# A change to a kernel

A Trainium2 kernel in raw Bass. Each change is traced through the code before it is run; then its result is given, and at the end why.

## The inputs

From the reference program:

~~~python
D_MODEL = 2048
BATCH = 1
SEQ = 256
DEPTH = 2
HEAD_DIM = 128
ROPE_THETA = 10000.0
NORM_EPS = 1e-6
A_HEADS = 8
A_WIDTH = A_HEADS * HEAD_DIM
DIL_CONFIGS = ((128, 1), (512, 4), (2048, 16))
B_HEADS = 4
B_VDIM = 2 * HEAD_DIM
B_WIDTH = B_HEADS * B_VDIM
Q_BLOCK = 128
C_HEADS = D_MODEL // HEAD_DIM
C_WIDTH = C_HEADS * HEAD_DIM
MOBA_BLOCK = 256
MOBA_TOPK = 3
MOBA_Q_CHUNK = 16
AB_IN = 3 * A_WIDTH + 3 * B_WIDTH + (A_WIDTH + B_WIDTH)
C_IN = 4 * C_WIDTH
N_AB = (DEPTH + 1) // 2
N_C = DEPTH // 2
DEPTH_2 = 1
GRID_W = 64
CTX_LEN = 256
EPS = 1e-6
D_SGU = D_MODEL // 4
SGU_HEADS = 4
SGU_HD = D_SGU // SGU_HEADS
SGU_CHUNK = 128
D_MLSTM = D_MODEL // 2
MLSTM_HEADS = 4
MLSTM_HD = D_MLSTM // MLSTM_HEADS
MLSTM_CHUNK = 128
QK_CONV = 3
D_POOL = D_MODEL // 4
POOL_WINDOWS = (2, 4, 8, 16)
POOL_GC = D_POOL // len(POOL_WINDOWS)
N_GATES = 2 * 2 * MLSTM_HEADS
OFF_U = 0
OFF_V = OFF_U + D_SGU
OFF_P = OFF_V + D_SGU
OFF_Q = OFF_P + D_POOL
OFF_O = OFF_Q + D_MLSTM
def setup_inputs(seed=0):
    out = dict(first_inputs(seed))
    for name, value in second_inputs(seed + 1).items():
        if name != "x":
            out[name + "_2"] = value
    return out
def setup_inputs(seed=0):
    import zlib
    import numpy as np
    out = dict(_drawn_inputs(seed))
    spreads = {}
    factors = {'norm_ab': 3.896,
     'subln_ab': 7.206,
     'norm_c': 8.0,
     'final_norm': 2.671,
     'ctx_2': 4.337,
     'c_ctx_2': 4.682,
     'ada_b_2': 2.958,
     'norm_mix_2': 4.111,
     'norm_ffn_2': 19.4,
     'sgu_norm_2': 8.0,
     'sgu_b_2': 4.645,
     'mlstm_norm_2': 41.325,
     'pool_scale_2': 3.379,
     'qk_conv_2': 3.021}
    for name, (base, spread) in spreads.items():
        noise = np.random.default_rng([zlib.crc32(name.encode()), seed]).standard_normal(out[name].shape)
        drawn = base * np.exp(spread * noise) if base else spread * noise
        out[name] = __import__('jax').numpy.asarray(drawn.astype(out[name].dtype))
    for name, factor in factors.items():
        out[name] = (out[name] * factor).astype(out[name].dtype)
    return out
~~~

## The kernel

This version passes the check below. Parts that the changes do not touch are left out, as marked.

~~~python
import math
from contextlib import ExitStack
import numpy as np
import concourse.bass as bass
from concourse import mybir
F32, F32R, BF16 = mybir.dt.float32, mybir.dt.float32r, mybir.dt.bfloat16
I32, U32 = mybir.dt.int32, mybir.dt.uint32
ALU, ACT, AX = mybir.AluOpType, mybir.ActivationFunctionType, mybir.AxisListType
P = 128
S = 256
T = S // P
D = 2048
# ... lines 13 to 25 left out
PH, PK, NK = 8, 16, 128
RING = 6
BATCH = 32
DIL = ((128, 1), (512, 4), (2048, 16))
def shape_constants():
# ... lines 31 to 37 left out
    eye = np.eye(P, dtype=np.float32)
# ... lines 39 to 63 left out
def kernel_body(nc, A, out):
    ctx = ExitStack()
    with ctx:
        BASE = 16512
        H_AT = BASE
        X_AT = H_AT + 65536
        XT_AT = X_AT + 16384
        RAW_AT = XT_AT + 32768
        WS_AT = RAW_AT + 32768
        C_AT = WS_AT + 32768
        cursor = [C_AT]
        def at(name, shape, offset, dt=F32):
            return nc.alloc_sbuf_tensor_at(name, shape, dt, offset=offset)
        def const(name, shape, dt=F32):
            t = at(name, shape, cursor[0], dt)
            size = int(np.prod(shape[1:])) * (2 if dt == BF16 else 4)
# ... lines 80 to 82 left out
        def sem(name):
            return ctx.enter_context(nc.semaphore(name))
# ... lines 85 to 94 left out
        eye = const("eye_sb", [P, P])
# ... lines 96 to 153 left out
        rows_of = [{n: at(f"row_c_{n}", [MH, 2, S], RAW_AT + 16384 + i * 2048) for i, n in enumerate(("i", "f", "b", "m", "a_true", "nm_true", "wk", "wp"))}]
        rows_of[0]["th"] = at("row_c_th", [MH, 2, S], rot_at)
        rows = {n: at(f"row_{n}", [MH, 2, S], XT_AT + 16384 + i * 2048) for i, n in enumerate(("i", "f", "b", "m", "a_true", "nm_true", "wk", "wp"))}
        rows["th"] = at("row_th", [MH, 2, S], WS_AT + 12480)
        rows_of.append(rows)
        v_one = at("v_one", [P, T, MH, MD + 1], WS_AT)
        v_weighed = [at(f"v_weighed{i}", [P, MD + 1], WS_AT + 8256 + i * 1056) for i in range(2)]
        from_state = [at(f"from_state{i}", [P, MD + 1], WS_AT + 10368 + i * 1056) for i in range(2)]
        num = [at(f"num{i}", [P, MD + 1], WS_AT + 12480 + i * 1056) for i in range(2)]
        e_arg = [at(f"e_arg{i}", [P, P], WS_AT + 14592 + i * 512) for i in range(2)]
        p_t = [at(f"p_t{i}", [P, P], WS_AT + 15616 + i * 512) for i in range(2)]
        conv = [at(f"conv{i}", [P, S], WS_AT + 8256 + i * 1024) for i in range(2)]
# ... lines 166 to 168 left out
        sgu_w = at("sgu_w_sb", [P, 4, P], WS_AT + 10368)
        windows = at("windows_sb", [P, T, 4, S], WS_AT)
        pooled = [at(f"pooled{i}", [P, S], XT_AT + i * 1024) for i in range(4)]
        pool_w = at("pool_w_sb", [P, 4, P], XT_AT + 4096)
        pool_g = at("pool_g", [P, 512], XT_AT + 6144)
        sgu_g = at("sgu_g", [P, 512], rot_at)
        mlstm_g = at("mlstm_g", [P, 1024], WS_AT + 18432)
        square_v = at("square_v", [P, 512], conv_c_at)
        square_y = [at(f"square_y{i}", [P, MD], WS_AT + 26880 + i * 1024) for i in range(2)]
        full = at("full", [P, K, S], first_const)
        diag = at("diag", [P, T, P], rot_at)
        junk = at("junk", [P, T, N], WS_AT + 28672)
        parts = at("parts", [P, T, 3, D], H_AT + 40960, BF16)
        rest = at("rest", [P, 2, 512], RAW_AT + 24576)
        hf_rows = nc.dram_tensor("hf_rows", (3, S, D), BF16, kind="Internal").ap()
        x_rows = nc.dram_tensor("x_rows", (S, D), F32, kind="Internal").ap()
        key_s = [at(f"key_s{t}", [P, 16, NK], H_AT + 8192 + t * 8192) for t in range(T)]
        key_tail = at("key_tail", [P, 4, NK], XT_AT)
        key_late = at("key_late", [P, 4, NK], XT_AT + 24576)
        pq_t = [at(f"pq_t{i}", [P, T, 4, P], H_AT + 24576 + i * 4096) for i in range(2)]
        less = [at(f"less{t}", [P, 4, NK], o) for t, o in ((0, WS_AT + 16384), (1, XT_AT + 26624))]
        cand = [at(f"cand{t}", [P, PH, 64], o) for t, o in ((0, WS_AT + 18432), (1, XT_AT + 2048))]
# ... lines 191 to 208 stand in the diff
        gate_t = const("gate_t", [P, S])
        side_t = [const(f"side_t{i}", [P, S]) for i in range(2)]
        count128 = const("count128_sb", [P, P])
        one_row = const("one_row", [P, BATCH], BF16)
# ... lines 213 to 221 left out
        u_ring = at("u_ring", [P, 4, D], WS_AT)
        u_more = at("u_more", [P, 2, D], X_AT)
        placed_w = [at(f"placed_w{t}", [P, NK, P], o) for t, o in ((0, H_AT), (1, XT_AT))]
        v_raw = [at(f"v_raw{i}", [P, D], o) for i, o in enumerate((WS_AT + 16384, WS_AT + 24576, first_const, first_const + 8192))]
# ... lines 226 to 229 left out
        xe = [at(f"xe{t}", [P, D], XT_AT + t * 8192) for t in range(T)]
        last_w = at("last_w", [P, D], XT_AT + 16384)
# ... lines 232 to 235 left out
        bank = ctx.enter_context(nc.psum_tensor("bank", [P, 8, 512], F32))
        x_landed = [sem(f"x_landed{i}") for i in range(4)]
        eye_landed, c_landed, const_landed, aux_landed = (sem(n) for n in ("eye_landed", "c_landed", "const_landed", "aux_landed"))
        w_landed = [sem(f"w_landed{i}") for i in range(RAW)]
        out_stored = sem("out_stored")
        passed, passed_pool = sem("passed"), sem("passed_pool")
        raw_used = sem("raw_used")
        hi_ready = sem("hi_ready")
        chunk_multiplied = sem("chunk_multiplied")
        ada_landed = [sem(f"ada_landed{i}") for i in range(2)]
        ada_used = sem("ada_used")
        evacuated = sem("evacuated")
        norm_step, act_step = sem("norm_step"), sem("act_step")
        blocks_turned, hi_written, lo_written = sem("blocks_turned"), sem("hi_written"), sem("lo_written")
        second_ready = sem("second_ready")
        roped, qk_turned, qk_copied, scored, shifted = sem("roped"), sem("qk_turned"), sem("qk_copied"), sem("scored"), sem("shifted")
        exped, weighed, p_turned, p_copied, mixed, mix_taken = (sem(n) for n in ("exped", "weighed", "p_turned", "p_copied", "mixed", "mix_taken"))
        names = """silu_done acc_summed row_taken gates_multiplied ml_a ml_row ml_exp conv_turned convolved conv_silu conv_scaled
# ... lines 254 to 256 left out
            rings_free half_spread halves_read placed one_hot weights_taken indices_copied values_high values_split values_multiplied vw_high vw_low gelued wg_ready idx_ready mix_squared mix_varied mix_rooted z_weighed y_turned y_high y_low row_summed rows_cleared bias_row_landed row_multiplied x_scaled mod_ready gates_added decays_spread coefs_taken k_turned cols_taken y_ready last_added last_squared last_root last_rooted out_scaled sgu_landed gates_copied gates_turned u_gated pool_taken ml_stated sgu_w_landed windows_landed mlstm_g_landed"""
        (silu_done, acc_summed, row_taken, gates_multiplied, ml_a, ml_row, ml_exp, conv_turned, convolved, conv_silu, conv_scaled,
         upd_weighed, upd_multiplied, upd_taken, ml_weighted, ml_scored, ml_taken, ml_mixed, ml_exponent, ml_exped, ml_scaled,
         mix_ready, mix_multiplied, mix_scaled, mix_gelu, mix_square, out_root, out_square, full_ready, part_copied, part_rest, part_low,
         back_turned, hf_stored, pq_copied, pq_turned, keys_copied, keys_kept, keys_scored, gate_shifted, gate_exped, chosen, chosen_turned,
         rings_free, half_spread, halves_read, placed, one_hot, weights_taken, indices_copied, values_high, values_split, values_multiplied, vw_high, vw_low, gelued, wg_ready, idx_ready, mix_squared, mix_varied, mix_rooted, z_weighed, y_turned, y_high, y_low, row_summed, rows_cleared, bias_row_landed, row_multiplied, x_scaled, mod_ready, gates_added, decays_spread, coefs_taken, k_turned, cols_taken, y_ready, last_added, last_squared, last_root, last_rooted, out_scaled, sgu_landed, gates_copied, gates_turned, u_gated, pool_taken, ml_stated, sgu_w_landed, windows_landed, mlstm_g_landed) = (sem(n) for n in names.split())
# ... lines 263 to 268 stand in the diff
        plan = {}
        chunks = tiles = 0
# ... lines 271 to 283 left out
        def wide(ap, shape):
            return ap.broadcast_to(shape)
# ... lines 286 to 302 left out
        def take_h(act, g, n, s):
            act.wait_ge(chunk_multiplied, PRE + g["c0"] * KC + K * (n + 1))
            act.sem_inc(passed, 1)
# ... lines 306 to 308 left out
        def gemm_act(act, g, take=False):
            def tile(n, s, before=take):
                for kk in range(K):
# ... lines 312 to 317 left out
                    act.activation(w_hi[:, kk % WS, :], raw[:, q % RAW, kk % KC, :], ACT.Copy).then_inc(hi_ready, 1)
            tile(0, 0, False)
            pairs_then_rest(act, g["n"], tile, 1)
            if take:
                take_h(act, g, g["n"] - 1, (g["n"] - 1) % 2)
                if g["n"] % 2:
                    act.sem_inc(evacuated, 1)
# ... lines 325 to 338 left out
        def gemm_dve(dve, g, take=None):
# ... lines 340 to 342 left out
            def step(n, s, before=True):
# ... lines 344 to 445 left out
        def split_hi_act(act, g, s):
# ... lines 447 to 450 left out
            act.activation(w_hi[:, s % WS, :], raw[:, q % RAW, s % KC, :], ACT.Copy).then_inc(hi_ready, 1)
# ... lines 452 to 502 left out
        def modulate(dve, i, v, k, to, last=True):
# ... lines 504 to 506 left out
            if to < 2 and k == 0:
                done = dve.tensor_scalar(o, ada_ring[:, i % 2, :], c_col[:, v, 0:1], None, ALU.mult)
            else:
                done = dve.scalar_tensor_tensor(o, ada_ring[:, i % 2, :], c_col[:, v, k:k + 1], o, ALU.mult, ALU.add)
            if last:
                done.then_inc(ada_used, 1)
        GROUPS = {
            "ab": [dict(kind="difference", q=3072, k=4096, v=5120, z=7168), dict(kind="difference", q=3584, k=4608, v=5632, z=7680),
                   dict(kind="dilated", q=0, k=1024, v=2048, z=6144), dict(kind="dilated", q=512, k=1536, v=2560, z=6656)],
            "c": [dict(kind="causal", q=512 * i, k=2048 + 512 * i, v=4096 + 512 * i, z=6144 + 512 * i) for i in range(4)],
        }
        LAYER = {n: dict(name=n, groups=GROUPS[n], into=plan[n + "_in"], out=plan[n + "_out"], p0=8 * i) for i, n in enumerate(("ab", "c"))}
        COLUMNS = ("z", "q", "k", "v")
        NEGATIVE = {"dilated": dil_neg, "difference": cau_neg, "causal": cau_neg}
# ... lines 521 to 524 left out
        LEAD = 5
        def pair(L, p):
            g = L["groups"][p // 2]
            return dict(kind=g["kind"], n=L["p0"] + p, tile=L["into"]["t0"] + 4 * (p // 2),
                        **{c: g[c] + 256 * (p % 2) for c in COLUMNS})
# ... lines 530 to 538 stand in the diff
            if s < 32:
                return (s - 28) // 2, 14 + s % 2
            return s // 16, s % 16
        def layer_sp(sp, L):
            g = L["into"]
            w = weights[g["name"]].rearrange("(q k p) n -> q p k n", k=KC, p=P)
            for n in range(16):
                at_ = L["groups"][n // 4][COLUMNS[n % 4]]
# ... lines 547 to 700 left out
        def pairs_pe(pe, L, s):
            for p in range(8):
                b = begins(L, p)
# ... lines 704 to 707 left out
                if s == b + 10 + later(L, p):
                    turn_p_pe(pe, L, p)
                if s == b + 13 + later(L, p):
                    mix_pe(pe, L, p)
                if s == turns_y(L, p):
                    turn_y_pe(pe, L, p)
        def pairs_act(act, L, s):
            for p in range(8):
                b = begins(L, p) + LEAD
# ... lines 717 to 720 left out
                if s == b + 10 + later(L, p):
                    copy_p_act(act, L, p)
                if s == b + 15 and L["groups"][p // 2]["kind"] == "difference":
                    square_act(act, L, p)
                if s == b + 17 and L["groups"][p // 2]["kind"] == "difference":
                    root_act(act, p)
                if s == turns_y(L, p) + LEAD:
                    y_high_act(act, L, p)
        def pairs_dve(dve, L, s):
            for p in range(8):
                b = begins(L, p) + LEAD
# ... lines 732 to 737 left out
                    shift_dve(dve, L, p)
                if s == b + 7:
# ... lines 740 to 746 stand in the diff
        def rope_dve(dve, L, p, c):
            pr = pair(L, p)
            src = h[:, :, pr[c]:pr[c] + 256].rearrange("p t (h d) -> p t h d", h=2)
            r = rot[:, :, :].rearrange("p t (h d) -> p t h d", h=2)
            cos = wide(rope_cos[:, :, :].unsqueeze(2), [P, T, 2, HD])
            sin = wide(rope_sin[:, :, :].unsqueeze(2), [P, T, 2, HD])
# ... lines 753 to 760 left out
        def turn_qk_pe(pe, L, p):
# ... lines 762 to 766 left out
            for i, c in enumerate("qk"):
                for hh in range(2):
                    for t in range(T):
                        last = pe.transpose(bank[:, 4 + i, (hh * T + t) * P:(hh * T + t + 1) * P],
                                            h[:, t, pr[c] + hh * HD:pr[c] + (hh + 1) * HD], eye[:, :])
            last.then_inc(qk_turned, 1)
        def copy_qk_act(act, L, p):
            act.wait_ge(qk_turned, PRE + pair(L, p)["n"] + 1)
            for i in range(2):
                last = act.activation(qk_t[i][:, :, :].rearrange("p h n -> p (h n)"), bank[:, 4 + i, :], ACT.Copy)
# ... lines 777 to 870 left out
        def weigh_z_pool(pool, i):
            if LAYER["ab"]["groups"][i]["kind"] == "difference":
# ... lines 873 to 875 left out
                pool.tensor_tensor(z, z, wide(subln[:, :].unsqueeze(1).unsqueeze(1), [P, T, 2, 256]), ALU.mult).then_inc(z_weighed, 1)
# ... lines 877 to 905 left out
        def y_high_act(act, L, p):
            pr = pair(L, p)
            act.wait_ge(y_turned, pr["n"] + 1)
            act.activation(h_r[:, :, pr["q"]:pr["q"] + 256], bank[:, 4, :].rearrange("p (t n) -> p t n", t=T), ACT.Copy).then_inc(y_high, 1)
# ... lines 910 to 956 left out
        def take_row_act(act, i):
            act.wait_ge(row_multiplied, i + 1)
            act.activation(m_row[i][:, :].rearrange("p (c n) -> p c n", c=4), bank[:, 4:8, :], ACT.Copy).then_inc(row_taken, 1)
# ... lines 960 to 968 left out
        def block_high_act(act, v, g, scale, shift, high):
# ... lines 970 to 977 left out
            act.activation(group(high, g), xg[:, g % 2, :].rearrange("p (k n) -> p k n", k=4), ACT.Copy).then_inc(hi_written, 1)
# ... lines 979 to 996 left out
        def normalise_one_act(act, u, t, src, to):
            act.wait_ge(norm_step, PRE + 3 * u + 3)
            act.activation(to[:, t, :], src[:, t, :], ACT.Copy, scale=small[:, 6 + t:7 + t]).then_inc(second_ready, 1)
# ... lines 1000 to 1032 left out
        def ctx_gemm_pe(pe):
            g = plan["ctx"]
            for s in range(4 * K):
# ... lines 1036 to 1042 left out
                if s == 28:
                    pe.wait_ge(row_taken, 1)
# ... lines 1045 to 1048 left out
        def ctx_gemm_act(act):
            g = plan["ctx"]
            for s in range(4 * K):
# ... lines 1052 to 1069 left out
                if s == 28:
                    act.activation(wg_parts[:, :, 0:16], wg[:, :, :], ACT.Copy).then_inc(wg_ready, 1)
# ... lines 1072 to 1079 left out
        def ctx_gemm_dve(dve):
            g = plan["ctx"]
            for s in range(4 * K):
# ... lines 1083 to 1090 left out
                if s in (8, 10):
                    t = (s - 8) // 2
                    done = dve.scalar_tensor_tensor(x[:, t, :], x[:, t, :], small[:, 6 + t:7 + t], row_w[:, :], ALU.mult, ALU.mult)
                    if t:
                        done.then_inc(x_scaled, 1)
# ... lines 1096 to 1142 left out
        def lat_gemm_act(act):
# ... lines 1144 to 1181 left out
            act.sem_inc(evacuated, 1)
# ... lines 1183 to 1243 left out
        def gates_act(act, u):
            act.wait_ge(gates_multiplied, u + 1)
            act.activation(gates_raw[:, :], bank[0:32, 4, 0:S], ACT.Copy).then_inc(gates_copied, 1)
# ... lines 1247 to 1260 left out
        def ctx_conv_act(act, i):
# ... lines 1262 to 1265 left out
            act.activation(conv_c[i % 2][:, :], bank[:, 4 + i % 4, 0:S], ACT.Copy, scale=conv_w[:, 8 + i, 1:2]).then_inc(conv_scaled, 1)
# ... lines 1267 to 1275 left out
        def ctx_cols_pe(pe, g):
            t, half = g // 2, g % 2
# ... lines 1278 to 1281 left out
        def ctx_cols_act(act, g):
            t, half = g // 2, g % 2
            act.wait_ge(k_turned, g + 1)
            act.activation(h[:, t, CTX_K + half * N:CTX_K + (half + 1) * N], bank[:, 4 + g, :], ACT.Copy, scale=MD ** -0.5).then_inc(cols_taken, 1)
# ... lines 1286 to 1296 left out
        def ctx_weigh_act(act, j):
# ... lines 1298 to 1304 left out
            act.activation(v_weighed_c[j % 2][:, MD:MD + 1], coef(0, d, t, hh), ACT.Copy).then_inc(upd_weighed, 1)
# ... lines 1306 to 1340 left out
        def ml_rows_dve(dve, u):
# ... lines 1342 to 1385 left out
            for d in range(2):
                step = -1 if d else 1
# ... lines 1388 to 1392 left out
            dve.tensor_tensor(decay_x[:, :, :], wide(m_from[:, :, :].rearrange("h d c -> h (d c)").unsqueeze(2), [MH, 4, MH]),
                              wide(eye[0:MH, 0:MH].unsqueeze(1), [MH, 4, MH]), ALU.mult).then_inc(decays_spread, 1)
# ... lines 1395 to 1405 left out
        def row_exps_act(act, u):
            rows = rows_of[u]
            act.wait_ge(ml_row, 3 * u + 3)
            for d in range(2):
                step = -1 if d else 1
# ... lines 1411 to 1416 left out
            for d in range(2):
                step = -1 if d else 1
# ... lines 1419 to 1446 left out
        def conv_act(act):
            blocks = conv_blocks()
            exps = row_exps_act(act, 1)
            for i in range(len(blocks) + 1):
                if i < len(blocks):
# ... lines 1452 to 1454 left out
                    act.activation(conv[i % 2][:, :], bank[:, 4 + i % 4, 0:S], ACT.Copy, scale=conv_w[:, b, 1:2]).then_inc(conv_scaled, 1)
# ... lines 1456 to 1467 left out
        def keys_cols_pe(pe, g):
            t, half = g // 2, g % 2
# ... lines 1470 to 1478 left out
        def keys_cols_act(act, g):
            t, half = g // 2, g % 2
            act.wait_ge(k_turned, 4 + g + 1)
            act.activation(h[:, t, K_AT + half * 512:K_AT + half * 512 + 512], bank[:, KEY_BANK[g], :], ACT.Copy, scale=MD ** -0.5).then_inc(cols_taken, 1)
# ... lines 1483 to 1556 left out
        def update_act(act, w0, ci):
            for j, (d, t, hh) in enumerate(units(ci)):
                if j >= 2:
                    act.wait_ge(upd_multiplied, w0 + j - 1)
                act.activation(v_weighed[j % 2][:, :], v_one[:, t, hh, :], ACT.Copy, scale=coef(0, d, t, hh)).then_inc(upd_weighed, 1)
# ... lines 1562 to 1613 left out
        def unit_act(act, ci):
# ... lines 1615 to 1620 left out
            for j in range(10):
                if j + 1 < 8:
                    exp(j + 1)
                if j < 8:
# ... lines 1625 to 1628 left out
                    act.activation(from_state[j % 2][:, :], bank[:, 6 + j % 2, 0:MD + 1], ACT.Copy, scale=coef(1, d, t, hh)).then_inc(ml_scaled, 1)
# ... lines 1630 to 1744 left out
        def mix_high_act(act, p):
            act.wait_ge(blocks_turned, PRE + NG * 4 + p + 1)
            act.activation(group(xt_hi, TURNS[p]), bank[:, TURN_BANK[p], :].rearrange("p (k n) -> p k n", k=4), ACT.Copy).then_inc(hi_written, 1)
# ... lines 1748 to 1856 left out
        def ffn_high_act(act, i):
# ... lines 1858 to 1862 left out
            act.activation(xt_hi[:, 2 * i:2 * i + 2, :], full[:, 2 * i:2 * i + 2, :], ACT.Copy).then_inc(hi_written, 1)
# ... lines 1864 to 1876 left out
        def part_high_act(act, g):
            t, c = part_columns(g)
            act.wait_ge(back_turned, g + 1)
            act.activation(parts[:, t, 0, c], bank[:, 6 + g % 2, :], ACT.Copy).then_inc(part_copied, 1)
# ... lines 1881 to 1884 left out
        def part_middle_act(act, g):
            t, c = part_columns(g)
            act.wait_ge(part_rest, g + 1)
            act.activation(parts[:, t, 1, c], rest[:, g % 2, :], ACT.Copy).then_inc(part_copied, 1)
# ... lines 1889 to 1923 left out
        def wq_act(act):
# ... lines 1925 to 1942 left out
                    store_parts_act(act)
                split_hi_act(act, WQ, s)
# ... lines 1945 to 1950 stand in the diff
            for s in range(4 * K):
                n, kk = s // K, s % K
# ... lines 1953 to 1968 left out
        def keys_turn_pe(pe, n):
# ... lines 1970 to 1972 left out
            for t in range(T):
                for j in range(4):
                    kk = 4 * n + j
                    last = pe.transpose(bank[:, 4 + t, j * P:(j + 1) * P], h[:, t, kk * P:(kk + 1) * P], eye[:, :])
                last.then_inc(pq_turned, 1)
        def copy_pq_act(act, n):
            for t in range(T):
                act.wait_ge(pq_turned, T * n + t + 1)
                act.activation(pq_t[n % 2][:, t, :, :], bank[:, 4 + t, :].rearrange("p (k n) -> p k n", k=4), ACT.Copy).then_inc(pq_copied, 1)
# ... lines 1982 to 1991 left out
        def copy_keys_act(act, n):
            for t in range(T):
                act.wait_ge(keys_scored, T * n + t + 1)
                act.activation(scores(n, t), bank[:, 4 + t, :].rearrange("p (k n) -> p k n", k=4), ACT.Copy).then_inc(keys_copied, 1)
        def keep_keys_act(act, n):
            act.drain()
            act.activation(key_late[:, :, :], scores(n, 1), ACT.Copy).then_inc(keys_kept, 1)
        def top16(dve, lists):
# ... lines 2000 to 2004 left out
            for values, left, best, where in lists:
# ... lines 2006 to 2010 left out
            for values, left, best, where in lists:
# ... lines 2012 to 2014 left out
            for values, left, best, where in lists:
                dve.max_index(where[:, 8:16], best[:, 8:16], left)
                yield
        def key_lists(dve, n, t, js, left):
            dve.wait_ge(keys_copied, T * n + t + 1)
            return top16(dve, [(scores(n, t)[:, j, :], left[:, j, :], top_v[:, t, 4 * n + j, :], top_i[:, t, 4 * n + j, :]) for j in js])
        def best_keys(dve, n, t, half):
            for _ in key_lists(dve, n, t, (2, 3) if half else (0, 1), less[0]):
                pass
        STAIRS = ((0, 0, 1, 16), (16, 1, 4, 8), (40, 4, 8, 4), (56, 8, 16, 1))
        def best_pairs(dve, t, heads):
            lists = top_v[:, t, :, :].rearrange("p (h i) k -> p h i k", i=2)
            hs = slice(heads[0], heads[-1] + 1)
            n = len(heads)
            for at_, a0, a1, nb in STAIRS:
                na = a1 - a0
                out = cand[t][:, hs, at_:at_ + na * nb]
                if na == 1:
                    dve.tensor_tensor(out, wide(lists[:, hs, 0, a0:a1], [P, n, nb]), lists[:, hs, 1, 0:nb], ALU.add)
                elif nb == 1:
                    dve.tensor_tensor(out, lists[:, hs, 0, a0:a1], wide(lists[:, hs, 1, 0:1], [P, n, na]), ALU.add)
                else:
                    dve.tensor_tensor(out.rearrange("p h (a b) -> p h a b", a=na), wide(lists[:, hs, 0, a0:a1].unsqueeze(3), [P, n, na, nb]),
# ... lines 2038 to 2046 stand in the diff
            for i in range(2):
                dve.tensor_scalar(code_s[t][:, i, :], spot, 3 - i, None, ALU.logical_shift_right)
# ... lines 2049 to 2061 left out
            dve.scalar_tensor_tensor(best_f[:, 0, :], f[:, 0, :], -48.0, f[:, 4, :], ALU.add, ALU.max)
            yield
            dve.drain()
            dve.tensor_scalar(f[:, 1, :], best_f[:, 0, :], 8.0, 8.0, ALU.mult, ALU.add)
            yield
            dve.tensor_scalar(f[:, 2, :], best_f[:, 0, :], 4.0, 24.0, ALU.mult, ALU.add)
            yield
            dve.drain()
            dve.scalar_tensor_tensor(f[:, 3, :], best_f[:, 0, :], 16.0, f[:, 1, :], ALU.mult, ALU.min)
            yield
            dve.scalar_tensor_tensor(f[:, 4, :], best_f[:, 0, :], 48.0, f[:, 2, :], ALU.add, ALU.min)
            yield
            dve.drain()
            dve.tensor_tensor(f[:, 5, :], f[:, 3, :], f[:, 4, :], ALU.min)
            yield
# ... lines 2077 to 2099 stand in the diff
            dve.drain().then_inc(gate_shifted, 1)
            yield
        def gate_dve(dve, t):
            g3 = gate_f[:, t, :].rearrange("p (h k) -> p h k", h=PH)
            dve.wait_ge(gate_exped, t + 1)
            dve.tensor_reduce(gate_s[:, 8 * t:8 * t + 8], g3, AX.X, ALU.add)
            dve.drain()
            dve.reciprocal(gate_s[:, 16 + 8 * t:24 + 8 * t], gate_s[:, 8 * t:8 * t + 8])
# ... lines 2108 to 2117 stand in the diff
                dve.tensor_copy(side_t[i][:, o], bank[:, 6 + t, (2 + i) * P:(3 + i) * P])
# ... lines 2119 to 2132 stand in the diff
            dve.tensor_tensor(one_row[:, :], one_row[:, :], eye[:, 2 * BATCH:3 * BATCH], ALU.add)
            take_choice_dve(dve, 0)
        def choose_later_dve(dve):
            last = WQ["n"] - 1
            dve.wait_ge(keys_kept, 1)
            yield from top16(dve, [(key_late[:, j, :], less[1][:, j, :], top_v[:, 1, 4 * (last - 1) + j, :], top_i[:, 1, 4 * (last - 1) + j, :]) for j in range(4)])
            yield from key_lists(dve, last, 1, range(4), less[1])
            yield from best_pairs(dve, 1, range(4))
            yield from best_pairs(dve, 1, range(4, PH))
            yield from name_experts(dve, 1)
# ... lines 2143 to 2159 stand in the diff
            return 2 * PRE + 2 * n + 2
        def experts_pool(pool):
            pool.wait_ge(rings_free, 1)
# ... lines 2163 to 2169 stand in the diff
                                        bass.IndirectOffsetOnAxis(ap=idx[:, n:n + 1], axis=0)).then_inc(u_landed[n % RING], 16)
        def experts_sp(sp):
            sp.wait_ge(hf_stored, 48)
            sp.wait_ge(rings_free, 1)
            for g in range(S // BATCH):
                if g >= 2:
                    sp.wait_ge(half_spread, 2 * PRE + 2 * BATCH * (g - 1))
                for i in range(3):
                    sp.dma_start(row_ring[BATCH * i:BATCH * (i + 1), g % 2, :], hf_rows[i, BATCH * g:BATCH * (g + 1), :]).then_inc(rows_landed[g % 2], 16)
        def experts_pe(pe):
            def row(n):
                g, i = n // BATCH, n % BATCH
                if i == 0:
                    pe.wait_ge(rows_landed[g % 2], 48 * (g // 2 + 1))
                for hf in range(2):
                    pe.wait_ge(halves_read, 2 * PRE + 2 * n + hf - 1)
                    for b in range(2):
                        c = (2 * hf + b) * 512
                        last = pe.matmul(bank[:, 2 * hf + b, :], wide(one_row[0:3 * BATCH, i:i + 1], [3 * BATCH, P]),
                                         row_ring[0:3 * BATCH, g % 2, c:c + 512], start=True, stop=True)
# ... lines 2190 to 2194 left out
                pe.matmul(bank[:, 4 + n // 4 % 2, (n % 4) * P:(n % 4 + 1) * P], hot_side1[:, n % 4, :], hot_side0[:, n % 4, :],
                          start=True, stop=True).then_inc(placed, 1)
# ... lines 2197 to 2202 stand in the diff
                    row(n + 2)
                place(n)
        def experts_act(act):
            def take(g):
                act.wait_ge(placed, PRE + 4 * g + 4)
                t = 4 * g // P
                act.activation(placed_w[t][:, :, 4 * g - t * P:4 * g - t * P + 4], bank[:, 4 + g % 2, :].rearrange("p (j c) -> p c j", j=4),
                               ACT.Copy).then_inc(weights_taken, 1)
            def mark(n):
                at_ = slice(n, n + 1)
# ... lines 2213 to 2218 left out
            def weigh(n):
# ... lines 2220 to 2222 left out
                act.drain()
                act.activation(hot_side0[:, n % 4, :], hot_side0[:, n % 4, :], ACT.Copy, scale=act_out[:, j:j + 1]).then_inc(one_hot, 1)
# ... lines 2225 to 2230 stand in the diff
                    act.wait_ge(idx_ready, 2)
                if n + 1 < S:
# ... lines 2233 to 2237 left out
        def experts_dve(dve):
# ... lines 2239 to 2246 left out
            later = choose_later_dve(dve)
            for n in range(S):
                dot(n)
                if n < P:
                    next(later, None)
                    if n % 4 == 3:
                        next(later, None)
# ... lines 2254 to 2259 stand in the diff
                    take_choice_dve(dve, 1)
        LAST = [(0, 0), (1, 0), (2, 0), (0, 1), (3, 0), (1, 1), (2, 1), (3, 1)] + [(j, c) for c in (2, 3) for j in range(4)]
# ... lines 2262 to 2287 left out
        def values_high_act(act, s):
            j, c = LAST[s]
            act.wait_ge(values_multiplied, 2 * PRE + 4 * LAST_B + s - 3)
            act.activation(w_hi[:, s % 4, :], v_raw[j][:, c * N:(c + 1) * N], ACT.Copy).then_inc(values_high, 1)
        def values_act(act):
            def four(m, first):
                for j in range(4):
                    b = 4 * m + j
                    act.wait_ge(values_multiplied, 2 * PRE + 4 * b - 4)
                    act.sem_inc(passed, 1)
# ... lines 2298 to 2301 left out
                    for c in range(4):
                        act.wait_ge(values_multiplied, 2 * PRE + 4 * b + c - 3)
                        act.activation(w_hi[:, c, :], v_raw[j][:, c * N:(c + 1) * N], ACT.Copy).then_inc(values_high, 1)
# ... lines 2305 to 2316 left out
        def values_dve(dve):
            def four(m, first):
                for j in range(4):
                    b = 4 * m + j
                    dve.wait_ge(vw_high, PRE + b + 1)
                    dve.sem_inc(passed, 1)
# ... lines 2323 to 2361 left out
        def last_norm_act(act):
# ... lines 2363 to 2373 left out
            for hf in range(2):
                cols = slice(hf * 1024, (hf + 1) * 1024)
                act.activation(x[:, 0, cols], xe[0][:, cols], ACT.Copy, scale=small[:, 6:7]).then_inc(out_half, 1)
# ... lines 2377 to 2420 left out
        def pe_program(pe):
            pe.sem_inc(chunk_multiplied, PRE)
            for s_ in (blocks_turned, qk_turned, scored, p_turned, mixed, placed):
                pe.sem_inc(s_, PRE)
            for s_ in (half_spread, values_multiplied):
                pe.sem_inc(s_, 2 * PRE)
# ... lines 2427 to 2433 left out
            update_pe(pe, 16, 0)
            pe.wait_ge(upd_taken, 24)
# ... lines 2436 to 2441 stand in the diff
        def act_program(act):
            for s_ in (hi_ready, act_step, hi_written, qk_copied, exped, p_copied, gelued, weights_taken, values_high, vw_high):
                act.sem_inc(s_, PRE)
            act.dma_start(eye[:, :], A["eye"]).then_inc(eye_landed, 16)
# ... lines 2446 to 2451 left out
            unit_act(act, 0)
            update_act(act, 16, 0)
# ... lines 2454 to 2459 stand in the diff
            act.drain()
            values_act(act)
            last_norm_act(act)
        def dve_program(dve):
            dve.sem_inc(raw_used, RAW * KC)
            dve.sem_inc(halves_read, 2 * PRE)
            for s_ in (evacuated, norm_step, lo_written, roped, shifted, weighed, mix_taken, one_hot, values_split, vw_low, ada_used):
                dve.sem_inc(s_, PRE)
# ... lines 2468 to 2476 left out
            unit_dve(dve, 1)
            mix_gemm_dve(dve)
# ... lines 2479 to 2485 stand in the diff
        aux_ready, aux_summed, ctx_landed, keys_landed = (sem(n) for n in ("aux_ready", "aux_summed", "ctx_landed", "keys_landed"))
        @block.vector
# ... lines 2488 to 2546 left out
~~~

## The check

Each version is built for the chip and then run in the instruction-level simulator with its race detector on. The run must end, and the outputs must be finite and agree with the reference within bounds. A version can fail by a data race, a semaphore race, a deadlock, NaN or inf, wrong values, a read of memory that it has not written, or a refusal by the build. The simulator fills memory that was never written with NaN and refuses most reads of bytes that still belong to an earlier tile. The race detector takes semaphore waits and drains, with what follows from them, as order. Queue order serves between TensorE's matmuls and transposes, except in the row-tile case below; on another engine it does not order a compute instruction's write after an earlier compute instruction's read, whatever the distance. It also counts as data races, when nothing orders them, two engines on one PSUM bank and 32-partition quadrant, reads included; two matmuls from different row tiles of one tiling mode into one bank and quadrant; and two Pool instructions in which different Q7 cores both read or both write the same 16 partitions, the cores being counted from each operand's start partition. A wait on an engine's compute instruction covers its earlier compute instructions. Most reads of SBUF or PSUM bytes last written under another tensor's name are refused, padding included.

## Change 1, to the kernel above

~~~diff
--- before.py
+++ after.py
@@ -191,18 +191,20 @@
         less2 = [at(f"less2{t}", [P, PH, 64], o) for t, o in ((0, WS_AT + 26624), (1, XT_AT + 10240))]
         code_s = [at(f"code_s{t}", [P, 2, PH * PK], o, U32) for t, o in ((0, WS_AT + 20480), (1, XT_AT + 4096))]
         code_f = [at(f"code_f{t}", [P, 6, PH * PK], o) for t, o in ((0, WS_AT + 21504), (1, XT_AT + 5120))]
-        match = [at(f"match{t}", [P, PH * PK, 16], o) for t, o in ((0, WS_AT), (1, XT_AT + 16384))]
+        match = [at(f"match{t}", [P, 2 * PH, PK, 16], o, BF16) for t, o in ((0, WS_AT), (1, XT_AT + 16384))]
+        named = [at(f"named{t}", [P, 2 * PH, PK, 16], RAW_AT + t * 8192, BF16) for t in range(T)]
         top_v = at("top_v", [P, T, 16, 16], RAW_AT + 16384)
         top_i = at("top_i", [P, T, 16, 16], RAW_AT + 18432, U32)
         top_f = at("top_f", [P, T, 16, 16], RAW_AT + 20480)
         best_v = at("best_v", [P, T, PH, PK], RAW_AT + 22528)
         best_i = at("best_i", [P, T, PH, PK], RAW_AT + 23552, U32)
-        best_f = at("best_f", [P, 2, PH * PK], RAW_AT + 25600)
+        best_f = at("best_f", [P, 2, PH * PK], RAW_AT + 25600, BF16)
         side = at("side", [P, T, 2, PH * PK], RAW_AT + 26624)
         expert_f = at("expert_f", [P, T, PH * PK], RAW_AT + 28672)
         gate_f = at("gate_f", [P, T, PH * PK], RAW_AT + 29696)
         gate_s = at("gate_s", [P, 32], RAW_AT + 30720)
         count16 = at("count16_sb", [P, 16], RAW_AT + 30848)
+        count_a = at("count_a", [P, PK, 16], RAW_AT + 30976, BF16)
         keys = at("keys", [P, 2, NK], RAW_AT + 31744)
         cursor[0] = first_const
         idx = const("idx", [P, S], U32)
@@ -263,6 +265,7 @@
         rows_landed = [sem(f"rows_landed{i}") for i in range(2)]
         u_landed = [sem(f"u_landed{i}") for i in range(RING)]
         x_saved, x_back = sem("x_saved"), sem("x_back")
+        lists_cast, names_spread, experts_named, numbers_turned, numbers_ready = (sem(n) for n in ("lists_cast", "names_spread", "experts_named", "numbers_turned", "numbers_ready"))
         v_landed = [sem(f"v_landed{i}") for i in range(4)]
         out_weighed, out_rate, out_half = sem("out_weighed"), sem("out_rate"), sem("out_half")
         block = ctx.enter_context(nc.Block())
@@ -530,9 +533,9 @@
         def begins(L, p):
             return 64 * (p // 2) + 53 + (p % 2) * (20 if L["groups"][p // 2]["kind"] == "difference" else 14)
         def turns_y(L, p):
-            return begins(L, p) + (26 if L["groups"][p // 2]["kind"] == "difference" else 16)
+            return begins(L, p) + (26 if L["groups"][p // 2]["kind"] == "difference" else 17)
         def later(L, p):
-            return 2 if L["groups"][p // 2]["kind"] == "difference" else 0
+            return 2 if L["groups"][p // 2]["kind"] == "difference" else 1
         def out_slot(s):
             if s < 28:
                 return s // 14, s % 14
@@ -740,7 +743,7 @@
                     weigh_dve(dve, L, p)
                 if s == b + 16 and L["groups"][p // 2]["kind"] == "difference":
                     vary_dve(dve, p)
-                if s == turns_y(L, p) + LEAD - 3 - 3 * later(L, p) // 2:
+                if s == turns_y(L, p) + LEAD - 3 * later(L, p):
                     out_dve(dve, L, p)
                 if s == turns_y(L, p) + LEAD + 1:
                     y_low_dve(dve, L, p)
@@ -1945,6 +1948,8 @@
             take_h(act, WQ, WQ["n"] - 1, (WQ["n"] - 1) % 2)
             copy_pq_act(act, WQ["n"] - 1)
             copy_keys_act(act, WQ["n"] - 1)
+            act.activation(count_a[:, :, :], wide(count16[:, :].unsqueeze(2), [P, PK, 16]), ACT.Copy)
+            spread_names_act(act, 0, 0, 6, 1)
             keep_keys_act(act, WQ["n"] - 2)
             take_row_act(act, 1)
         def wq_dve(dve):
@@ -2038,9 +2043,20 @@
                                       wide(lists[:, hs, 1, 0:nb].unsqueeze(2), [P, n, na, nb]), ALU.add)
                 yield
             yield from top16(dve, [(cand[t][:, j, :], less2[t][:, i, :], best_v[:, t, j, :], best_i[:, t, j, :]) for i, j in enumerate(heads)])
+        def cast_lists_dve(dve, t, h0, h1):
+            js = slice(2 * h0, 2 * h1)
+            dve.drain()
+            dve.tensor_copy(top_f[:, t, js, :].rearrange("p j k -> p (j k)"), top_i[:, t, js, :].rearrange("p j k -> p (j k)")).then_inc(lists_cast, 1)
+        def spread_names_act(act, t, h0, h1, done):
+            act.wait_ge(lists_cast, done)
+            for i in range(2):
+                lists = top_f[:, t, :, :].rearrange("p (h i) a -> p h i a", i=2)[:, h0:h1, i, :]
+                last = act.activation(named[t][:, i * PH + h0:i * PH + h1], wide(lists.unsqueeze(3), [P, h1 - h0, 16, PK]), ACT.Copy)
+            last.then_inc(names_spread, 1)
         def name_experts(dve, t):
-            dve.tensor_copy(top_f[:, t, :, :].rearrange("p j k -> p (j k)"), top_i[:, t, :, :].rearrange("p j k -> p (j k)"))
-            yield
+            if t:
+                cast_lists_dve(dve, t, 0, PH)
+                yield
             dve.drain()
             spot = best_i[:, t, :, :].rearrange("p h k -> p (h k)")
             f = code_f[t]
@@ -2077,23 +2093,29 @@
             dve.drain()
             dve.tensor_tensor(best_f[:, 1, :], f[:, 0, :], f[:, 5, :], ALU.subtract)
             yield
-            for i in range(2):
+            m, spots = match[t], best_f[:, :, :].rearrange("p i (h k) -> p (i h) k", k=PK)
+            size = 4 if t else 2 * PH
+            pieces = [slice(g, g + size) for g in range(0, 2 * PH, size)]
+            dve.drain()
+            dve.wait_ge(names_spread, 1)
+            for gs in pieces:
+                dve.tensor_tensor(m[:, gs], wide(spots[:, gs, :].unsqueeze(2), [P, size, 16, PK]), wide(count_a[:, :, :].unsqueeze(1), [P, size, 16, PK]), ALU.is_equal)
+                yield
+            dve.drain()
+            dve.wait_ge(names_spread, 3 if t else 2)
+            for gs in pieces:
+                dve.tensor_tensor(m[:, gs], m[:, gs], named[t][:, gs], ALU.mult)
+                yield
+            for half in (8, 4, 2):
                 dve.drain()
-                dve.tensor_tensor(match[t][:, :, :], wide(best_f[:, i, :].unsqueeze(2), [P, PH * PK, 16]),
-                                  wide(count16[:, :].unsqueeze(1), [P, PH * PK, 16]), ALU.is_equal)
+                dve.tensor_tensor(m[:, :, 0:half, :], m[:, :, 0:half, :], m[:, :, half:2 * half, :], ALU.add)
                 yield
-                dve.drain()
-                step = 1 if t else PH
-                for j in range(0, PH, step):
-                    m = match[t][:, j * PK:(j + step) * PK, :].rearrange("p (h k) a -> p h k a", k=PK)
-                    named = top_f[:, t, :, :].rearrange("p (h i) a -> p h i a", i=2)[:, j:j + step, i, :]
-                    dve.tensor_tensor(m, m, wide(named.unsqueeze(2), [P, step, PK, 16]), ALU.mult)
-                    yield
-                dve.drain()
-                dve.tensor_reduce(side[:, t, i, :], match[t][:, :, :], AX.X, ALU.add)
-                yield
+            dve.drain()
+            dve.tensor_tensor(side[:, t, :, :].rearrange("p i (h k) -> p (i h) k", k=PK), m[:, :, 0, :], m[:, :, 1, :], ALU.add)
+            yield
             dve.drain()
             dve.scalar_tensor_tensor(expert_f[:, t, :], side[:, t, 0, :], float(NK), side[:, t, 1, :], ALU.mult, ALU.add)
+            dve.drain().then_inc(experts_named, 1)
             yield
             g3 = gate_f[:, t, :].rearrange("p (h k) -> p h k", h=PH)
             dve.tensor_tensor(g3, best_v[:, t, :, :], wide(best_v[:, t, :, 0:1], [P, PH, PK]), ALU.subtract)
@@ -2108,10 +2130,12 @@
             dve.drain()
             dve.tensor_tensor(g3, g3, wide(gate_s[:, 16 + 8 * t:24 + 8 * t].unsqueeze(2), [P, PH, PK]), ALU.mult)
             dve.drain().then_inc(chosen, 1)
+        def take_numbers_dve(dve, t):
+            dve.wait_ge(numbers_turned, t + 1)
+            dve.tensor_copy(idx[:, t * P:(t + 1) * P], bank[:, 6 + t, 0:P]).then_inc(numbers_ready, 1)
         def take_choice_dve(dve, t):
             o = slice(t * P, (t + 1) * P)
             dve.wait_ge(chosen_turned, t + 1)
-            dve.tensor_copy(idx[:, o], bank[:, 6 + t, 0:P])
             dve.tensor_copy(gate_t[:, o], bank[:, 6 + t, P:2 * P])
             dve.tensor_scalar(neg_gate_t[:, o], bank[:, 6 + t, P:2 * P], -1.0, None, ALU.mult)
             for i in range(2):
@@ -2119,14 +2143,18 @@
             dve.drain().then_inc(idx_ready, 1)
         def choose_dve(dve):
             last = WQ["n"] - 1
+            cast_lists_dve(dve, 0, 0, 6)
             for _ in best_pairs(dve, 0, range(6)):
                 pass
             for _ in key_lists(dve, last, 0, range(4), less[0]):
                 pass
+            cast_lists_dve(dve, 0, 6, PH)
             for _ in best_pairs(dve, 0, range(6, PH)):
                 pass
             for _ in name_experts(dve, 0):
                 pass
+            dve.sem_inc(rings_free, 1)
+            take_numbers_dve(dve, 0)
             gate_dve(dve, 0)
             dve.tensor_tensor(one_row[:, :], eye[:, 0:BATCH], eye[:, BATCH:2 * BATCH], ALU.add)
             dve.drain()
@@ -2143,17 +2171,19 @@
         def gate_exp_act(act, t):
             act.wait_ge(gate_shifted, t + 1)
             act.activation(gate_f[:, t, :], gate_f[:, t, :], ACT.Exp).then_inc(gate_exped, 1)
+        def numbers_turn_pe(pe, t):
+            pe.wait_ge(experts_named, t + 1)
+            if t == 0:
+                pe.wait_ge(row_taken, 2)
+            pe.transpose(bank[:, 6 + t, 0:P], expert_f[:, t, :], eye[:, :]).then_inc(numbers_turned, 1)
         def choose_turn_pe(pe, t):
             pe.wait_ge(chosen, t + 1)
-            if t == 0:
-                pe.wait_ge(row_taken, 2)
             b = bank[:, 6 + t, :]
-            pe.transpose(b[:, 0:P], expert_f[:, t, :], eye[:, :])
             pe.transpose(b[:, P:2 * P], gate_f[:, t, :], eye[:, :])
             for i in range(2):
                 last = pe.transpose(b[:, (2 + i) * P:(3 + i) * P], side[:, t, i, :], eye[:, :])
             last.then_inc(chosen_turned, 1)
-        GATE_AT, TURN_AT = 112, 120
+        NAMES_AT, GATE_AT, TURN_AT = 74, 100, 108
         def u_slot(n):
             return u_ring[:, n % RING, :] if n % RING < 4 else u_more[:, n % RING - 4, :]
         def read(n):
@@ -2163,7 +2193,7 @@
             pool.wait_ge(x_saved, 16)
             for n in range(S):
                 if n % P == 0:
-                    pool.wait_ge(idx_ready, n // P + 1)
+                    pool.wait_ge(numbers_ready, n // P + 1)
                 if n >= RING:
                     pool.wait_ge(halves_read, read(n - RING))
                 pool.indirect_dma_start(u_slot(n), None, A["peer_u_2"][0],
@@ -2197,6 +2227,8 @@
             row(0)
             row(1)
             for n in range(S):
+                if n == GATE_AT:
+                    numbers_turn_pe(pe, 1)
                 if n == TURN_AT:
                     choose_turn_pe(pe, 1)
                 if n + 2 < S:
@@ -2225,6 +2257,8 @@
             act.wait_ge(idx_ready, 1)
             mark(0)
             for n in range(S):
+                if n == NAMES_AT:
+                    spread_names_act(act, 1, 0, PH, 3)
                 if n == GATE_AT:
                     gate_exp_act(act, 1)
                 if n + 1 == P:
@@ -2254,6 +2288,8 @@
                 if n == GATE_AT - 1:
                     for _ in later:
                         raise AssertionError("the choice of the second half is still going on")
+                if n == GATE_AT + 3:
+                    take_numbers_dve(dve, 1)
                 if n == GATE_AT + 7:
                     gate_dve(dve, 1)
                 if n == TURN_AT + 7:
@@ -2436,6 +2472,7 @@
             unit_pe(pe, 1)
             mix_gemm_pe(pe)
             wq_pe(pe)
+            numbers_turn_pe(pe, 0)
             choose_turn_pe(pe, 0)
             experts_pe(pe)
             values_pe(pe)
@@ -2454,6 +2491,7 @@
             unit_act(act, 1)
             mix_gemm_act(act)
             wq_act(act)
+            spread_names_act(act, 0, 6, PH, 2)
             gate_exp_act(act, 0)
             act.wait_ge(keys_landed, 48)
             experts_act(act)
@@ -2479,7 +2517,6 @@
             ffn_rms_dve(dve)
             wq_dve(dve)
             choose_dve(dve)
-            dve.sem_inc(rings_free, 1)
             experts_dve(dve)
             values_dve(dve)
             last_norm_dve(dve)
~~~

### Trace

1. Hunks in order.
 - `match` becomes BF16 [P,16,16,16]. `named[0/1]` is new at RAW_AT and RAW_AT+8192. `best_f` becomes BF16. `count_a` is new at RAW_AT+30976.
 - Five semaphores are added.
 - `turns_y` goes 16 to 17 and `later` 0 to 1 for pairs that are not "difference"; the `out_dve` step formula changes.
 - `wq_act` gains the `count_a` write and the first `spread_names_act`.
 - `cast_lists_dve` and `spread_names_act` are new, and `name_experts` has a new body.
 - `take_numbers_dve` is split out of `take_choice_dve`. `choose_dve` casts early and increments `rings_free` early.
 - `numbers_turn_pe` is split out; NAMES_AT/GATE_AT/TURN_AT become 74/100/108; Pool waits on `numbers_ready`.
 - The PE, ACT and DVE expert loops and the PE and ACT programs get the matching calls. The old `rings_free` increment goes.

2. Space. Old `match` was 128·16·4 = 8192 bytes; new is 16·16·16·2 = 8192. `named` takes RAW_AT+0..8192 and +8192..16384, and `top_v` starts at +16384. `count16` ends at 30848+64 = 30912. `count_a` runs 30976..31488, and `keys` starts at 31744. `best_f` shrinks in place. No new overlap appears among the RAW names in this hunk. `placed_w[1]` is 65536 bytes from XT_AT and so covers all of RAW, but ACT writes it only for g≥32, placing n≥128, long after `named[1]` is read.

3. Who used RAW_AT+0..16384 before `named[0]`? The weight ring `raw`, read by ACT (`split_hi_act`) and by the low split on DVE. ACT writes `named[0]` after `act.wait_ge(lists_cast, done)`. That increment comes from DVE after all of `wq_dve` and a drain. DVE's low split needs the high part from ACT, so ACT's own earlier reads are also behind the wait. The size of `raw` is left out; `top_v` at +16384 is filled during the WQ phase, which fits a ring of 16384 bytes.

4. `count_a` reads `count16` on ACT, yet `act.wait_ge(keys_landed, 48)` stands later in `act_program`. Is the DMA ordered? ACT has just run `copy_keys_act(act, WQ["n"]-1)`, waiting on `keys_scored` from PE, whose matmuls need the `keys` tensor. If PE's wait covers the loads of both `keys` and `count16`, the order follows. The loads and PE's wait are in left-out lines. The old DVE read of `count16` likewise shows no wait of its own, only `keys_copied`, the same chain. No fault is shown.

5. Values. `count_a[p,a,k]` = a. `spots` is [P,(i h),k], broadcast over a. `named[i*PH+h, a, k]` = `top_f[2h+i, a]`. The product keeps one nonzero at a = spot, and halves 8, 4, 2 then 0+1 fold all sixteen a's. Group g = i·8+h matches `side` viewed as "(i h) k". Indices reach 127, exact in bf16. `best_f[:,0]` is a: min(16a, 8a+8, 4a+24, a+48) gives 16, 40, 56 at a = 1, 4, 8, matching STAIRS. Both a and b are 0..15, also exact. The sums are `tensor_tensor` with one nonzero term, not a reduction. Operands have at most three free dimensions.

6. Coverage of `named[0]`: calls (0,6) and (6,8) fill both i halves. `cast_lists_dve(dve,0,0,6)` writes lists 0..11, chosen by n = 0..2. The second cast writes 12..15 after `key_lists(last,0)`. ACT's first spread reads 0..11 only, disjoint from the second cast. DVE drains before each cast.

7. Counts. `lists_cast` goes 1, 2, 3 and is awaited at 1, 2, 3. `names_spread` goes 1, 2, 3, awaited 1 then 2 for t=0, and 1 then 3 for t=1. Each has one incrementing engine. `count_a` precedes spread 1 on ACT, so waiting for 1 covers it.

8. Deadlock at the start? ACT blocks at spread 1 before `keep_keys_act` and `take_row_act(1)`. DVE reaches the first cast without either. `key_lists(last,0)` needs `keys_copied`, already incremented. DVE then waits for spread 2, behind `take_row_act`, which needs only PE's `row_multiplied`. PE next runs `numbers_turn_pe(0)`, waiting on `experts_named` 1, then `row_taken` 2. DVE increments `gate_shifted` before `take_numbers_dve`, so ACT's exp can run. The chain closes.

9. `rings_free` earlier: `name_experts` ends in `dve.drain().then_inc(gate_shifted, 1)`, so reads of WS (`match[0]`, `code_f[0]`, `cand[0]`) are finished. `names_spread` 2 puts ACT past `take_row_act`, hence PE past the row product. The rest of `choose_dve` touches `gate_f`, `gate_s`, constants and banks. `row_ring`'s address is left out, but `placed_w` leaves RAW, XT and H no lasting room for it.

10. Bank 6+t: PE writes 0:P, DVE copies it, then PE's `choose_turn_pe` waits on `chosen`, incremented by a DVE drain after that copy. Is there overlap of PE with DVE in the bank? None for either t. A later transpose clears bits, not data, as the Trainium skill's PSUM page states, so `expert_f`'s columns would survive anyway.

11. Does the generator finish by n = 99? Through n=99 there are 100+25 = 125 `next` calls. `top16` is partly left out; its five hinted operations give 5·16 = 80 yields. Stairs give 8, the cast 1, visible code steps 7, then 4+4+3+1+1+1 = 14. That is 110 plus the yields of thirteen left-out lines and the shift loop; fifteen would fit. About eight is plausible, so the AssertionError looks unreached.

12. Second half ordering. The cast is call 89, at n=71 (88 calls end with n=70). ACT waits at 74, having served earlier rows, so DVE can reach 71. DVE waits for `names_spread` 3 near call 109, n about 87, well after ACT's 74. PE's turn at 100 needs work finished by DVE at 99. `take_numbers_dve` at 103 follows `dot(103)`, whose row PE issues in iteration 101, after the turn at 100. `gate_dve` at 107 needs ACT's 100; PE at 108 needs DVE's 107, whose row was issued at 105. Pool needs `numbers_ready` 2 only at n=128, supplied at 103. No cycle.

13. Attention steps for dilated and causal pairs: the P turn goes 10 to 11, mix 13 to 14, out 18 to 19, y turn 16 to 17. The gap of out over turn remains 2. Difference pairs: out was 26+5−3−3 = 25, now 26+5−6 = 25. The next pair begins 14 later, so this y turn falls at its step 3, and `y_low` at its DVE step 9 instead of 8. Could bank 4 now be taken first by the next `turn_qk_pe`? Its step and waits are left out. At step 3 or later the p loop still issues the old pair's y turn first. Last pair: begins 259, `y_low` at 282, before out step 28 at 284. Pair 6 has `y_low` at 268, needed by PE at 268, with DVE running ahead. No fault is visible.

14. New semaphores: a rough count stays below the 256 on the core, of which some are reserved.

15. Nothing printed fails. The riskiest new access is ACT's write of `named[0]` over the weight ring, closed by `act.wait_ge(lists_cast, done)`. Left-out risks are the one-step shift of the attention schedule and the `count16` landing. The forecast is a pass.

Verdict before the run: it passes the check (chance of passing: 73 in 100).

### Result

The version failed with a data race.

~~~text
RaceCondition: Single-core race (core 0)
READ(one_row_207) without proper synchronization with prior op WRITE(one_row_207) which is DVE instruction #2276, but this READ is only synchronized with DVE instructions through #2274.
Prior Instruction I-4488 : DVE TensorTensor out=[dt.bfloat16@one_row_207_set:[[32, 128], [1, 32]]] in=[dt.bfloat16@one_row_207_set:[[32, 128], [1, 32]], dt.float32@eye_sb_59_set+64:[[128, 128], [1, 32]]] op=AluOpType.add 
Current Instruction I-15004 :  PE Matmult wait:S[halves_read]>=7 out=[dt.float32@bank_set:[[4096, 128], [1, 512]]] in=[dt.bfloat16@row_ring_213_set:[[4096, 96], [1, 512]], dt.bfloat16@one_row_207_set:[[32, 96], [0, 128]]] start_tensor_calc=True stop_tensor_calc=True tile_size=(128, 128) tile_position=(0, 0) 
~~~

## Trying a fix

PE matmul I-15004 reads `one_row`, whose second add is DVE #2276 (I-4488); PE is ordered only through DVE #2274. In `choose_dve` both adds follow `gate_dve(dve, 0)`, so the `chosen` increment that `choose_turn_pe(pe, 0)` awaits precedes them. Formerly `rings_free` followed all of `choose_dve`; `experts_sp` waited on it, and PE inherited the adds through `rows_landed`. The change moved `dve.sem_inc(rings_free, 1)` ahead of the adds, breaking that order. The wait `halves_read>=7` counts initial increments only. PE needs a completion after the adds. The `idx_ready` drain ends `take_choice_dve(dve, 0)`, so awaiting 1 supplies it and keeps `rings_free` early. ACT already awaits `idx_ready` 1; Pool reads `idx` behind `numbers_ready`. No other printed reader shows the slip.

~~~diff
--- before.py
+++ after.py
@@ -2475,4 +2475,5 @@
             numbers_turn_pe(pe, 0)
             choose_turn_pe(pe, 0)
+            pe.wait_ge(idx_ready, 1)
             experts_pe(pe)
             values_pe(pe)
~~~

The drain that raises `idx_ready` to 1 follows both writes of `one_row`, so every row matmul is ordered after them. DVE needs only `chosen_turned` 1, which PE has already issued, so no cycle arises. The second `idx_ready` increment comes later from the same engine and is safe for this wait. The remaining risk is a hidden fault later, in the second half's choice or in left-out addresses exposed by early `rings_free`; a pass is likelier. Chance of passing: 82 in 100.

The patched version passed the check.

The run confirms that awaiting `idx_ready` 1 orders the adds before PE's reads; the patched version was not run on a chip. It cures the fault and keeps `rings_free` early, but orders more than needed: `row(0)` now also waits for the copies in `take_choice_dve(dve, 0)`. `row(1)` already waits for `halves_read` of `2 * PRE + 1`, one more than DVE's initial increment. Placing both adds above `gate_dve(dve, 0)` would let `chosen` cover them.

## Why change 1 failed

The deciding rule is that engines run unsynchronised and only semaphores order them, as the Trainium skill's architecture page states. Before the change, DVE's single late increment protected `one_row` through the chain from SP's wait to the row DMAs to PE, although no printed wait in `experts_pe` was aimed at that tensor. A chip has the same unordered pair and could multiply by unfinished selectors; whether timing would expose it was not run.

The trace in hindsight. Step 9 failed. It saw `rings_free` move earlier but asked only whether the memory for the rings was free, and passed over `one_row` with "The rest of `choose_dve` touches `gate_f`, `gate_s`, constants and banks." It assumed that the semaphore published nothing except free space. The diff of change 1 shows the first `dve.tensor_tensor(one_row[:, :], ...)` line after the new increment, and the kernel listing shows the second right after that hunk. Asking what PE's `wide(one_row[0:3 * BATCH, i:i + 1], ...)` waits for would have exposed the gap.

Step 10 found the `chosen` wait but used it only for the PSUM bank, and did not ask which DVE writes come after the drain behind it. The patched version adds the later wait that was missing. Step 15's "Nothing printed fails" is false, and its riskiest access was the wrong one. Step 13's "The next pair begins 14 later" applies only within one group.

To carry over. When a semaphore increment is moved earlier, list every read and write it used to follow and now precedes, and trace each conflicting access to those bytes, including one ordered only through a DMA on another queue, to a wait that still covers the earlier one.
